# A change to a kernel

A Trainium2 kernel in Tile for eight cores. Each change is traced through the code before it is run; then its result is given, and at the end why.

## The inputs

From the reference program:

~~~python
D_MODEL = 1024
BATCH = 1
SEQ = 2048
DEPTH = 1
SSM_WIDTH = 512
SSM_GROUP = 16
SSM_GROUPS = SSM_WIDTH // SSM_GROUP
SSM_STATE = 64
ATT_HEADS = 8
ATT_HEAD_DIM = 64
ATT_WIDTH = ATT_HEADS * ATT_HEAD_DIM
KV_LATENT = 128
IDX_HEADS = 4
IDX_HEAD_DIM = 64
TOPK_MAX = 256
Q_BLOCK = 128
FFN_HIDDEN = ((-(-8 * D_MODEL // 3) + 255) // 256) * 256
IN_SIZES = (SSM_WIDTH, ATT_WIDTH, KV_LATENT, IDX_HEADS * IDX_HEAD_DIM, IDX_HEAD_DIM, IDX_HEADS, D_MODEL, D_MODEL)
D_IN = sum(IN_SIZES)
EPS = 1e-6
kernel_name = "hybrid_s5_dsa_swiglu_adaln"
~~~

The reference program's inputs, by name, type and shape, before any split over the cores:

~~~text
x: bfloat16 [1, 2048, 1024]
c: bfloat16 [1, 1024]
w_mod: bfloat16 [1, 1024, 6144]
b_mod: bfloat16 [1, 6144]
norm1_g: bfloat16 [1, 1024]
w_in: bfloat16 [1, 1024, 3524]
ssm_a_re: bfloat16 [1, 32, 64]
ssm_a_im: bfloat16 [1, 32, 64]
ssm_log_dt: bfloat16 [1, 32]
ssm_b_re: bfloat16 [1, 32, 64, 16]
ssm_b_im: bfloat16 [1, 32, 64, 16]
ssm_c_re: bfloat16 [1, 32, 16, 64]
ssm_c_im: bfloat16 [1, 32, 16, 64]
ssm_d: bfloat16 [1, 512]
w_ssm_glu: bfloat16 [1, 512, 2048]
b_ssm_glu: bfloat16 [1, 2048]
kv_norm_g: bfloat16 [1, 128]
idx_k_norm_g: bfloat16 [1, 64]
w_uk: bfloat16 [1, 128, 8, 64]
w_uv: bfloat16 [1, 128, 8, 64]
w_attn_proj: bfloat16 [1, 512, 1024]
w_out: bfloat16 [1, 1024, 1024]
norm2_g: bfloat16 [1, 1024]
w_ffn_gate: bfloat16 [1, 1024, 2816]
w_ffn_up: bfloat16 [1, 1024, 2816]
w_ffn_down: bfloat16 [1, 2816, 1024]
final_g: bfloat16 [1024]
~~~

## The kernel

This version passes the check below. Parts that the changes do not touch are left out, as marked.

~~~python
import math
import numpy as np
import concourse.bass as bass
from concourse import mybir
from concourse.replica_groups import PhysicalAddress, get_dma_mask_from_physical, logical_to_physical_core_id
F32 = mybir.dt.float32
BF16 = mybir.dt.bfloat16
F16 = mybir.dt.float16
ACT = mybir.ActivationFunctionType
OP = mybir.AluOpType
AX = mybir.AxisListType
CORES = ("core_a", "core_b", "hbm")
GROUPS = [list(range(8))]
EPS = 1e-6
NEG = -1.0e30
MAGIC = 12582912.0
TWO_PI = 2.0 * math.pi
D, HID, TOPK = 1024, 2816, 256
C_XS, C_Q, C_IX, C_GA = 0, 512, 1024, 1476
N_IX = 452
SPAN = 2.0 ** 13
ACC = 2.0 ** -14
DELTA = SPAN * 2.0 ** -31
QS = 256.0
NEG_S = -3.0 * SPAN
RLB = 5
NIT = 16
NST = 8
NITA = 15
RING = 6
NPRE = 4
NO_A = (4, 13, 14, 15)
def input_shard_spec():
    return {
        "w_mod": (None, None, CORES),
        "b_mod": (None, CORES),
    }
def kernel(tc, ins, outs):
# ... lines 39 to 43 left out
    with st:
# ... lines 45 to 48 left out
        ring = st.enter_context(tc.sbuf_pool(name="ring", bufs=1))
        phase = contextlib.ExitStack()
        st.enter_context(phase)
        def newpool(name):
            phase.close()
            return phase.enter_context(tc.sbuf_pool(name=name, bufs=1, reuse_waits="tile"))
        er = newpool("er")
        ps = st.enter_context(tc.psum_pool(name="ps", bufs=4))
        pl = st.enter_context(tc.psum_pool(name="pl", bufs=2))
        def T(shape, dt, name, p=cst, **kw):
            return p.tile(list(shape), dt, name=name, **kw)
        def mmps(name="mm"):
            return ps.tile([128, 512], F32, name=name, tag="mm")
        def allgather(dst, src, stream=None):
            with tc.collective(replica_groups=GROUPS, shared_outs=[dst], sems=1, stream=stream) as cc:
                (r,) = cc.sems
                n = len(src.shape) - 1
                f = " ".join("abcd"[:n])
                inc = cc.remote_dma_broadcast_einops(dst, src, remote_sem=r, repeat=f"R p {f} -> S p R {f}")
                cc.wait_inc(r, inc, acquire=[dst])
        def alltoall(dst, src, stream=None):
            with tc.collective(replica_groups=GROUPS, shared_outs=[dst], sems=1, stream=stream) as cc:
                (r,) = cc.sems
                inc = cc.remote_dma_broadcast_einops(
                    dst, src, remote_sem=r, rearrange="R (S c) f -> S (R c) f", sizes={"S": 8, "R": 8})
                cc.wait_inc(r, inc, acquire=[dst])
        ET = mybir.EngineType
# ... lines 76 to 90 left out
        def wview(name, c0=None, c1=None):
            v = ins[name][0]
            if c0 is not None:
                v = v[:, c0:c1]
            return v.rearrange("(k p) n -> p k n", p=128)
# ... lines 96 to 112 left out
        def bcast(ap_1d, n, name):
            t = T([128, n], BF16, name)
            pool.dma_start(t[:], ap_1d.unsqueeze(0).broadcast_to([128, n]))
            return t
# ... lines 117 to 126 left out
        def rsqrt_pool(dst, src, w):
            pool.tensor_tensor(out=dst, in0=src, in1=mhalf[:, 0:w], op=OP.pow)
        tp = ps.tile([128, 512], BF16, name="tp", tag="mm")
# ... lines 130 to 140 left out
        for acc, n, lv, off in ((accA, 128, lvA, 1024.0), (accB, 256, lval, 0.0)):
            vec.tensor_scalar(acc[:], ddB[:, :, 0:n], lv[:, 0:1], NEG_S * ACC, op0=OP.is_gt, op1=OP.mult)
            dst = ddd if n == 128 else ddB
            vec.tensor_scalar(dst[:], ddB[:, :, 0:n], off, -DELTA * ACC, op0=OP.add, op1=OP.mult)
            vec.tensor_tensor(out=acc[:], in0=acc[:], in1=dst[:], op=OP.add)
        actc = T([128, 3], F32, "actc")
# ... lines 147 to 160 left out
        for kh in range(2):
            pm = pl.tile([128, 1024], F32, name="pm", tag="pb")
# ... lines 163 to 167 left out
        tp2 = ps.tile([128, 512], BF16, name="tp2", tag="mm")
# ... lines 169 to 181 left out
        sq = [T([128, D], BF16, f"sq{t}", er) for t in range(2)]
        act.activation(sq[0][:], x_sb[:, 0, :], ACT.Square, accum_out=ssv[:, 0:1])
        act.activation(sq[1][:], x_sb[:, 1, :], ACT.Square, accum_out=ssv[:, 1:2])
        vec.tensor_scalar(ssv[:], ssv[:], 1.0 / D, EPS, op0=OP.mult, op1=OP.add)
        rs1 = T([128, 2], F32, "rs1")
# ... lines 187 to 190 left out
        def wtile(name, shape, view, after=None):
            t = T(shape, BF16, name, ring, tag="w", bufs=RING)
            if after is not None:
                vec.tensor_copy(t[:, 0, 0:1], after)
            sp.dma_start(t[:], view)
            return t
        pidg = pool.partition_id()
        def mine(name, pat):
            v = ins[name][0].rearrange("(g s) " + pat + " -> s g " + pat, s=8)
            return v[bass.ds(pidg, 1)].rearrange("o g " + pat + " -> (o g) " + pat)
# ... lines 201 to 228 left out
        pts_ = [pl.tile([128, 1024], F32, name="pix", tag="pb") for _ in range(2)]
        trs = {}
        def xtrans(k):
            tx = mmps("tx")
            for k2 in range(2):
                for t in range(2):
                    pe.transpose(tx[:, 256 * k2 + 128 * t:256 * k2 + 128 * t + 128], xn[:, t, 128 * (k + k2):128 * (k + k2) + 128], idf[:])
                trs[k + k2] = tx[:, 256 * k2:256 * k2 + 256]
        def proj(k):
            for t in range(2):
                for i, u in enumerate((uh, ul)):
                    pe.matmul(pts_[t][:, 0:N_IX], lhsT=u[:, k, 128 * t:128 * t + 128], rhs=wix[:, k, :],
                              start=(k == 0 and i == 0), stop=(k == 7 and i == 1))
        for k in range(0, 8, 2):
            xtrans(k)
        for k in range(8):
            ut = T([128, 256], F32, "ut", wk, tag="w", bufs=11)
            act.activation(ut[:], trs[k], ACT.Identity, scale=a1[:, k:k + 1], bias=shift1[:, k:k + 1])
            vec.tensor_copy(uh[:, k, :], ut[:])
            vec.tensor_tensor(out=ul[:, k, :], in0=ut[:], in1=uh[:, k, :], op=OP.subtract)
# ... lines 249 to 258 left out
        svt = ps.tile([128, 512], BF16, name="svt", tag="mm")
# ... lines 260 to 262 left out
        def xs_proj(gp, g2):
            if g2 == 0:
                pxs.append(mmps("px"))
            g = 2 * gp + g2
            for k in range(8):
                pe.matmul(pxs[gp][:, 256 * g2:256 * g2 + 256], lhsT=wxs[:, k, 128 * g:128 * g + 128], rhs=uh[:, k, :], start=(k == 0), stop=(k == 7))
        def xs_copy(gp):
            act.copy(xst[:, 2 * gp:2 * gp + 2, :].rearrange("p a b -> p (a b)"), pxs[gp][:])
# ... lines 271 to 276 left out
        for t in range(2):
            act.activation(jq[:, 0:128], pts_[t][:, 0:128], ACT.Square, scale=128.0 ** -0.5, accum_out=st2[:, t, 0:1])
            act.activation(jq[:, 128:192], pts_[t][:, 384:448], ACT.Square, scale=0.125, accum_out=st2[:, t, 1:2])
        vec.tensor_scalar(st2[:], st2[:], EPS, None, op0=OP.add)
        r2_ = T([128, 2, 2], F32, "r2_")
        rsqrt_pool(r2_[:].rearrange("p a b -> p (a b)"), st2[:].rearrange("p a b -> p (a b)"), 4)
        s8 = T([128, 2, 4], F32, "s8")
        for t in range(2):
            for h in range(4):
                act.activation(jq[:, 0:64], pts_[t][:, 128 + 64 * h:192 + 64 * h], ACT.Square, accum_out=s8[:, t, h:h + 1])
        r8 = T([128, 2, 4], F32, "r8")
        def inv_norm(t):
            vec.tensor_scalar(s8[:, t], s8[:, t], 1e-30, None, op0=OP.add)
            rsqrt_pool(r8[:, t], s8[:, t], 4)
        kth = ps.tile([128, 1024], F16, name="kth", tag="mm")
# ... lines 292 to 300 left out
        KT = T([128, 8, 256], F16, "KT", big, tag="KT")
# ... lines 302 to 305 left out
        cth = ps.tile([128, 1024], F16, name="cth", tag="mm")
# ... lines 307 to 320 left out
        def q_ops(t):
# ... lines 322 to 326 left out
            def tr(src, dst):
                th = ps.tile([128, 512], F16, name="thq", tag="mm")
                for h in range(4):
                    pe.transpose(th[:, 128 * h:128 * h + 128], src[:, h].rearrange("p a b -> p (a b)"), idh[:])
                return lambda: act.copy(dst[:, :, 128 * t:128 * t + 128], th[:].rearrange("p (h q) -> p h q", h=4))
# ... lines 332 to 357 left out
        for t in range(2):
            vec.tensor_scalar(wrow[:, t, :], wa[:, t, :], wsum[:, t:t + 1], SPAN * ACC / QS, op0=OP.mult, op1=OP.mult)
        qb[2]()
        m24 = T([128, 24], BF16, "m24")
# ... lines 362 to 376 left out
        low_edge = [
            lambda: vec.tensor_scalar(wn[:], wrow[:], 0.0, None, op0=OP.min),
            lambda: vec.tensor_reduce(out=lo[:], in_=wn[:], axis=AX.X, op=OP.add),
            lambda: vec.tensor_scalar(lo[:], lo[:], gkm[:, 0:1], 8.02 * QS / ACC, op0=OP.mult, op1=OP.mult),
            lambda: vec.tensor_scalar(m6lo[:, 2], lo[:], -(2.0 ** -10) * SPAN, None, op0=OP.add),
            lambda: vec.tensor_scalar(m6hi[:, 2], lo[:], (1.0 - 2.0 ** -10) * SPAN, None, op0=OP.add)]
        md = newpool("md")
        def pt_(name, shape=(128, 4)):
            return T(list(shape), F32, name, md)
        def ptt(o, a, b, op):
            pool.tensor_tensor(out=o, in0=a, in1=b, op=op)
        def pts(o, a, s1, s2, o1, o2=None):
            if o2 is None:
                pool.tensor_scalar(o, a, s1, None, op0=o1)
            else:
                pool.tensor_scalar(o, a, s1, s2, op0=o1, op1=o2)
        are, aim = svec[:, 0:4], svec[:, 4:8]
# ... lines 394 to 413 left out
        NP = 9
# ... lines 415 to 419 left out
        def outer(o, v, w):
            ptt(o, v.unsqueeze(1).broadcast_to([128, 4, NP]), w.unsqueeze(2).broadcast_to([128, 4, NP]), OP.mult)
# ... lines 422 to 425 left out
        outer(mg[:, 0], nir[:], ar[:])
        outer(mg[:, 1], nio[:, 0:NP], ar[:])
        for kd in (0, 2):
            pool.tensor_copy(ang[:, kd + 1], ang[:, kd])
            pts(ang[:, kd], ang[:, kd], 0.25, None, OP.add)
        angf = ang[:].rearrange("p a g n -> p (a g n)")
        rnd2 = pt_("rnd2", (128, 16 * NP))
        pts(rnd2[:], angf, MAGIC, MAGIC, OP.add, OP.subtract)
        ptt(angf, angf, rnd2[:], OP.subtract)
        lb = pt_("lb", (128, 2, 4))
        lba = pt_("lba", (128, 2, 4))
        pts(lba[:, 1], tau[:], 0.0, None, OP.add)
        pts(lba[:, 0], tau[:], 0.25, None, OP.add)
        lbr = pt_("lbr", (128, 2, 4))
        pts(lbr[:], lba[:], MAGIC, MAGIC, OP.add, OP.subtract)
        ptt(lba[:], lba[:], lbr[:], OP.subtract)
        for g in range(4):
            pts(lng[:, 1, g, :], nio[:], t8[:, g:g + 1], None, OP.mult)
        tiles = ((accA, 128, 1024), (accB, 256, 2048))
        def score(t, s0=0, s1=99):
            step = -1
            acc, n, tot = tiles[t]
            rs_ = 512 // n
            for h, r0 in [(h, r0) for q in range(0, 8, 2 * rs_) for h in range(4) for r0 in (q, q + rs_)]:
                step += 1
                if not s0 <= step < s1:
                    continue
                pi = mmps("pi") if step % 2 == 0 else pl.tile([128, 1024], F32, name="pi", tag="pb")[:, 0:512]
                kr = KT[:, r0:r0 + rs_, 0:n]
                pv = pi if step % 2 else pi[:]
                pe.matmul(pv, lhsT=qhT[:, h, 128 * t:128 * t + 128], rhs=kr, start=True, stop=False)
                pe.matmul(pv, lhsT=qlT[:, h, 128 * t:128 * t + 128], rhs=kr, start=False, stop=True)
                rl = T([128, 512], F32, "rl", md, tag="rl", bufs=RLB)
                act.activation(rl[:], pv, ACT.Relu)
                av = acc[:, r0:r0 + rs_, :].rearrange("p r j -> p (r j)")
                vec.scalar_tensor_tensor(out=av, in0=rl[:], scalar=wrow[:, t, h:h + 1], in1=av, op0=OP.mult, op1=OP.add)
        def tables():
            act.activation(mg[:], mg[:], ACT.Exp)
            act.activation(trg[:].rearrange("p a g n -> p (a g n)"), angf, ACT.Sin, scale=TWO_PI)
            act.activation(lb[:], lba[:], ACT.Sin, scale=TWO_PI)
        trg = pt_("trg", (128, 4, 4, NP))
        crt = pt_("crt", (128, 2, 4, 16))
        crn = pt_("crn", (128, 2, 4, 16))
        def ctab(i):
            tcp = ps.tile([128, 512], BF16, name="tcp", tag="mm")
            pe.transpose(tcp[:, 0:64], crow[:, i].rearrange("p a b -> p (a b)"), idb[0:64, 0:64])
            act.copy(crt[:, i].rearrange("p g c -> p (g c)"), tcp[:, 0:64])
            act.mul(crn[:, i].rearrange("p g c -> p (g c)"), tcp[:, 0:64], -1.0)
        score(0, 0, 2)
        qb_copies = [qb[3](), qb[4]()]
        score(0, 2, 4)
        qb_copies[0]()
        score(0, 4, 6)
        qb_copies[1]()
        score(0, 6)
        score(1, 0, 2)
        xs_copy(1)
        score(1, 2, 6)
        tables()
        score(1, 6, 7)
        ctab(0)
        score(1, 7, 10)
        ctab(1)
        for i, fn in enumerate(low_edge):
            score(1, 10 + i, 11 + i)
            fn()
        score(1, 15, 16)
        accs = [a[:].rearrange("p r j -> p (r j)") for a in (accA, accB)]
        cst_t = lng
        jkA = T([128, 1024], BF16, "jkA", md, tag="rl", bufs=RLB)
        def tiny(name, w=1):
            return T([128, w], F32, name, sml, tag=name, bufs=2)
        def countA(neg_thr, c):
            act.activation(jkA[:], accs[0], ACT.Sign, scale=1.0 / ACC, bias=neg_thr, accum_out=c)
        cs2 = T([128, 2, 2], F32, "cs2", sml)
        for e in range(2):
            countA(nedge[:, e:e + 1], cs2[:, e, 0:1])
        act.activation(lng[:, 0], lng[:, 1], ACT.Identity, bias=actc[:, 0:1])
        lnrs = {}
        for hf in (0, 1):
            lnrs[hf] = T([128, 4, 256], F32, f"lnr{hf}", md, tag=("lnr", "Ep")[hf])
            act.activation(lnrs[hf][:], lng[:, hf], ACT.Identity, bias=actc[:, 1:2])
            act.activation(lnrs[hf][:], lnrs[hf][:], ACT.Identity, bias=actc[:, 2:3])
        for hf in range(2):
            ptt(trg[:, 2 * hf:2 * hf + 2], trg[:, 2 * hf:2 * hf + 2], mg[:, hf].unsqueeze(1).broadcast_to([128, 2, 4, NP]), OP.mult)
        ptt(lb[:], lb[:], mg[:, 1, :, 1].unsqueeze(1).broadcast_to([128, 2, 4]), OP.mult)
        m8 = pt_("m8")
        pool.tensor_copy(m8[:], mg[:, 1, :, 8])
        den = pt_("den")
        tq = pt_("tq")
        ptt(den[:], are, are, OP.mult)
        ptt(tq[:], aim, aim, OP.mult)
        ptt(den[:], den[:], tq[:], OP.add)
        pool.tensor_tensor(out=den[:], in0=den[:], in1=mone[:], op=OP.pow)
        lm1 = pt_("lm1")
        pts(lm1[:], lb[:, 0], -1.0, None, OP.add)
        cre = pt_("cre")
        cim = pt_("cim")
        ptt(cre[:], lm1[:], are, OP.mult)
        ptt(tq[:], lb[:, 1], aim, OP.mult)
        ptt(cre[:], cre[:], tq[:], OP.add)
        ptt(cre[:], cre[:], den[:], OP.mult)
        ptt(cim[:], lb[:, 1], are, OP.mult)
        ptt(tq[:], lm1[:], aim, OP.mult)
        ptt(cim[:], cim[:], tq[:], OP.subtract)
        ptt(cim[:], cim[:], den[:], OP.mult)
        def bc16(a):
            return a.unsqueeze(2).broadcast_to([128, 4, 16])
        bbr = pt_("bbr", (128, 4, 16))
        bbi = pt_("bbi", (128, 4, 16))
        tb = pt_("tb", (128, 4, 16))
        ptt(bbr[:], br[:], bc16(cre[:]), OP.mult)
        ptt(tb[:], bi[:], bc16(cim[:]), OP.mult)
        ptt(bbr[:], bbr[:], tb[:], OP.subtract)
        ptt(bbi[:], bi[:], bc16(cre[:]), OP.mult)
        ptt(tb[:], br[:], bc16(cim[:]), OP.mult)
        ptt(bbi[:], bbi[:], tb[:], OP.add)
        WET = T([128, 4, 8, 16], BF16, "WET", md)
        WSWT = T([128, 4, 8, 16], BF16, "WSWT", md)
        WY = T([128, 4, 9, 16], BF16, "WY", md)
        WY2 = T([128, 4, 9, 16], BF16, "WY2", md)
        def pair(dst, n, terms, op):
            os_ = []
            for q, (kd, coef) in enumerate(terms):
                o = T([128, 4, 9, 16], F32, f"pr{q}", md, tag=f"pr{q}")
                ptt(o[:, :, 0:n, :], coef.unsqueeze(2).broadcast_to([128, 4, n, 16]),
                    trg[:, kd, :, 0:n].unsqueeze(3).broadcast_to([128, 4, n, 16]), OP.mult)
                os_.append(o[:, :, 0:n, :])
            ptt(dst[:], os_[0], os_[1], op)
        pair(WET, 8, ((0, bbr[:]), (1, bbi[:])), OP.subtract)
        X = T([128, 4, 256], BF16, "X", big, tag="X")
        alltoall(X[:].rearrange("p g j -> p (g j)"), xst[:].rearrange("p g j -> p (g j)"))
        pair(WSWT, 8, ((1, bbr[:]), (0, bbi[:])), OP.add)
        for hf in (0, 1):
            ptt(lng[:, hf], lng[:, hf], lnrs[hf][:], OP.subtract)
        pair(WY, 9, ((2, crt[:, 0]), (3, crt[:, 1])), OP.subtract)
        def f_cst():
            act.activation(cst_t[:], lng[:], ACT.Sin, scale=TWO_PI)
        CTt, STt = cst_t[:, 0], cst_t[:, 1]
        wide = T([128, 2048], F32, "wide", md)
        w16 = wide[:].bitcast(F16)
        y16, j16 = w16[:, 0:2048], w16[:, 2048:4096]
        def countB(thr, c):
            vec.tensor_scalar(j16, y16, thr, None, op0=OP.is_ge, op1=OP.add, accum_out=c)
        wukT = T([128, 4, 128], BF16, "wukT", md)
        qT = T([128, 4, 256], F16, "qT", md, tag="zc")
        qlat = T([128, 8, 256], F16, "qlat", big)
        qlv = qlat[:].rearrange("p (a b) j -> p a b j", b=2)
        def f_wuk():
            tw = ps.tile([128, 512], BF16, name="tw", tag="mm")
            for hp in range(4):
                pe.transpose(tw[:, 128 * hp:128 * hp + 128], wuk[:, 128 * hp:128 * hp + 128], idb[:])
            act.copy(wukT[:].rearrange("p a b -> p (a b)"), tw[:])
        def f_q(gp):
            pq = mmps("pq")
            for g2 in range(2):
                hp = 2 * gp + g2
                for k in range(8):
                    pe.matmul(pq[:, 256 * g2:256 * g2 + 256], lhsT=wq[:, k, 128 * hp:128 * hp + 128], rhs=uh[:, k, :],
                              start=(k == 0), stop=(k == 7))
            act.copy(qT[:, 2 * gp:2 * gp + 2, :].rearrange("p a b -> p (a b)"), pq[:])
        def f_ql(h2, hh):
            pa = mmps("pqa")
            for i in range(2):
                hp = 2 * hh + i
                pe.matmul(pa[:, 256 * i:256 * i + 256], lhsT=wukT[64 * h2:64 * h2 + 64, hp, :],
                          rhs=qT[64 * h2:64 * h2 + 64, hp, :], start=True, stop=True)
            act.mul(qlv[:, 2 * hh:2 * hh + 2, h2, :], pa[:].rearrange("p (a j) -> p a j", a=2), 0.125)
# ... lines 594 to 596 left out
        def f_gmm(i):
            pgs[i] = pg = pl.tile([128, 1024], F32, name="pg", tag="pb")
            for f in range(4):
                for k in range(8):
                    pe.matmul(pg[:, 256 * f:256 * f + 256], lhsT=wg[i][:, k, 128 * f:128 * f + 128], rhs=uh[:, k, :],
                              start=(k == 0), stop=(k == 7))
        def f_gev(i):
            dst = (sga, sgb)[i // 2]
            act.activation(dst[:, 4 * (i % 2):4 * (i % 2) + 4, :].rearrange("p a b -> p (a b)"), pgs[i][:], ACT.Sigmoid)
        gbc = T([128, 3, D], BF16, "gbc", big)
        mrow = T([24, 128], BF16, "mrow")
        def f_row():
            tpm = ps.tile([128, 512], BF16, name="tpm", tag="mm")
            pe.transpose(tpm[0:24, 0:128], m24[:], idb[:])
            act.copy(mrow[:], tpm[0:24, 0:128])
            scr = nc.dram_tensor("gate_rows", [3, D], BF16).ap()
            sp.dma_start(scr.rearrange("i (k p) -> (i k) p", p=128), mrow[:])
            sp.dma_start(gbc[:], scr.unsqueeze(0).broadcast_to([128, 3, D]))
        wes = {}
        def f_we(src, nm):
            dst = T([128, 4, 128], BF16, nm, md, tag="wsw" if nm == "WSW" else nm)
            wes[nm] = dst
            tt_ = ps.tile([128, 512], BF16, name="tt_", tag="mm")
            for g in range(4):
                pe.transpose(tt_[:, 128 * g:128 * g + 128], src[:, g].rearrange("p l c -> p (l c)"), idb[:])
            act.copy(dst[:].rearrange("p g m -> p (g m)"), tt_[:])
        ss = {}
        WT = T([128, 4, 128], BF16, "WT", md)
        def f_toep():
            fpad = T([128, 4, 240], BF16, "fpad", md)
            ypad = T([128, 4, 256], BF16, "ypad", md)
            ss["pads"] = (fpad, ypad)
            pair(WY2, 9, ((3, crn[:, 0]), (2, crn[:, 1])), OP.add)
            pool.memset(fpad[:], 0.0)
            pool.memset(ypad[:], 0.0)
            ss["dgd"] = dgd = T([128, 4, 128], BF16, "dgd", md, tag="dgd")
            for g in range(4):
                pts(dgd[:, g, :], idf[:], svec[:, 8 + g:9 + g], None, OP.mult)
            pool.tensor_copy(fpad[:, :, 112:128], WET[:, :, 7, :])
            pool.tensor_copy(ypad[:, :, 128:256], WY[:, :, 0:8, :].rearrange("p g l c -> p g (l c)"))
        def f_ptz():
            (fpad, ypad), dgd = ss["pads"], ss["dgd"]
            ptz = pl.tile([128, 1024], F32, name="ptz", tag="pb")
            for g in range(4):
                for l in range(8):
                    pe.matmul(ptz[:, 128 * g:128 * g + 128], lhsT=fpad[:, g, 112 - 16 * l:240 - 16 * l],
                              rhs=ypad[:, g, 128 - 16 * l:256 - 16 * l], start=(l == 0), stop=False)
                pe.matmul(ptz[:, 128 * g:128 * g + 128], lhsT=idb[:], rhs=dgd[:, g, :], start=False, stop=True)
            act.copy(WT[:].rearrange("p g m -> p (g m)"), ptz[:, 0:512])
        def f_ep(gp):
            if gp == 0:
                ss["Ep"] = T([128, 4, 256], F32, "Ep", md, tag="Ep")
                ss["Zs"] = T([128, 4, 256], F32, "Zs", md, tag="lnr")
                pool.memset(ss["Zs"][:, :, 0:1], 0.0)
            pe1, pe2 = mmps("pe1"), mmps("pe2")
            for g2 in range(2):
                g = 2 * gp + g2
                pe.matmul(pe1[:, 256 * g2:256 * g2 + 256], lhsT=wes["WE"][:, g, :], rhs=X[:, g, :], start=True, stop=True)
                pe.matmul(pe2[:, 256 * g2:256 * g2 + 256], lhsT=wes["WSW"][:, g, :], rhs=X[:, g, :], start=True, stop=True)
            sl = slice(2 * gp, 2 * gp + 2)
            t1 = T([128, 512], F32, "t1", md, tag="rl", bufs=RLB)
            ev = ss["Ep"][:, sl].rearrange("p a b -> p (a b)")
            vec.tensor_tensor(out=ev, in0=pe1[:], in1=CTt[:, sl].rearrange("p a b -> p (a b)"), op=OP.mult)
            vec.tensor_tensor(out=t1[:], in0=pe2[:], in1=STt[:, sl].rearrange("p a b -> p (a b)"), op=OP.mult)
            ptt(ev, ev, t1[:], OP.add)
        def f_zs(gp):
            Ep, Zs = ss["Ep"], ss["Zs"]
            for g in (2 * gp, 2 * gp + 1):
                vec.tensor_tensor_scan(out=Zs[:, g, 1:256], data0=m8[:, g:g + 1].broadcast_to([128, 255]), data1=Ep[:, g, 0:255],
                                       initial=0.0, op0=OP.mult, op1=OP.add)
            if gp == 0:
                ss["zc"] = T([128, 4, 256], BF16, "zc", md, tag="zc")
                ss["zsn"] = T([128, 4, 256], BF16, "zsn", md, tag="zsn")
                pool.memset(ss["zc"][:, :, 0:1], 0.0)
                pool.memset(ss["zsn"][:, :, 0:1], 0.0)
            sl = slice(2 * gp, 2 * gp + 2)
            ptt(ss["zc"][:, sl, 1:256], Zs[:, sl, 1:256], CTt[:, sl, 0:255], OP.mult)
            ptt(ss["zsn"][:, sl, 1:256], Zs[:, sl, 1:256], STt[:, sl, 0:255], OP.mult)
        gy = T([128, 4, 256], BF16, "gy", big, tag="xst")
        def f_y(gp):
            py = mmps("py")
            for g2 in range(2):
                g = 2 * gp + g2
                o = py[:, 256 * g2:256 * g2 + 256]
                pe.matmul(o, lhsT=WT[:, g, :], rhs=X[:, g, :], start=True, stop=False)
                pe.matmul(o, lhsT=WY[:, g, 1:9, :].rearrange("p l c -> p (l c)"), rhs=ss["zc"][:, g, :], start=False, stop=False)
                pe.matmul(o, lhsT=WY2[:, g, 1:9, :].rearrange("p l c -> p (l c)"), rhs=ss["zsn"][:, g, :], start=False, stop=True)
            act.activation(gy[:, 2 * gp:2 * gp + 2, :].rearrange("p a b -> p (a b)"), py[:], ACT.Gelu_apprx_tanh)
        from functools import partial as P_
        fill = {0: [f_row, f_wuk], 1: [P_(f_we, WET, "WE")], 2: [P_(f_we, WSWT, "WSW")], 3: [P_(f_q, 0)], 4: [f_cst, P_(f_q, 1)],
                5: [P_(f_ql, 0, 0)], 6: [P_(f_ql, 0, 1), f_toep, P_(f_gmm, 0)], 7: [P_(f_ep, 0), P_(f_ql, 1, 0), P_(f_ql, 1, 1), P_(f_gmm, 1)],
                8: [P_(f_ep, 1), P_(f_gev, 0)], 9: [P_(f_gmm, 2)], 10: [P_(f_zs, 0), P_(f_gev, 1)],
                11: [P_(f_zs, 1), P_(f_gmm, 3)], 12: [P_(f_gev, 2)],
                13: [f_ptz, P_(f_gev, 3)], 14: [P_(f_y, 0)], 15: [P_(f_y, 1)]}
        ttA = tiny("ttA")
        vec.tensor_scalar(y16, accs[1], 1.0 / ACC, None, op0=OP.mult)
        for e in range(2):
            countB(edges[e], cs2[:, e, 1:2])
        ge, lt_ = tiny("ge", 4), tiny("lt_", 4)
        lo2, hi2, wd2 = (tiny(nm, 2) for nm in ("lo2", "hi2", "wd2"))
        csf = cs2[:].rearrange("p e t -> p (e t)")
        vec.tensor_tensor(out=lt_[:], in0=csf, in1=cut4[:], op=OP.is_lt)
        vec.tensor_tensor(out=ge[:], in0=csf, in1=cut4[:], op=OP.is_ge)
        for m6_, on, big_ in ((m6lo, lt_, NEG), (m6hi, ge, -NEG)):
            vec.scalar_tensor_tensor(out=m6_[:, 0:2].rearrange("p e t -> p (e t)"), in0=on[:], scalar=big_, in1=edge4[:], op0=OP.mult, op1=OP.add)
        vec.tensor_reduce(out=lo2[:], in_=m6lo[:].rearrange("p e t -> p t e"), axis=AX.X, op=OP.max)
        vec.tensor_reduce(out=hi2[:], in_=m6hi[:].rearrange("p e t -> p t e"), axis=AX.X, op=OP.min)
        vec.tensor_tensor(out=wd2[:], in0=hi2[:], in1=lo2[:], op=OP.subtract)
        wts = [T([128, NIT + 1], F32, f"wt{t}", sml, bufs=1) for t in range(2)]
        wt1 = wts[1]
        tt1 = tiny("ttB")
        vec.scalar_tensor_tensor(out=tt1[:], in0=wd2[:, 1:2], scalar=0.5, in1=lo2[:, 1:2], op0=OP.mult, op1=OP.add)
        vec.scalar_tensor_tensor(out=ttA[:], in0=wd2[:, 0:1], scalar=-0.5, in1=lo2[:, 0:1], op0=OP.mult, op1=OP.subtract)
        for t in (1, 0):
            vec.tensor_scalar(wts[t][:], pw2[:], wd2[:, t:t + 1], 0.5, op0=OP.mult, op1=OP.mult)
        loB = None
        state = [[ttA, wts[0], None], [tt1[:], wt1]]
        itA = [0]
        def stepA_count():
            state[0][2] = tiny("cA")
            countA(state[0][0][:, 0:1], state[0][2][:])
        def stepA_less():
            wt = state[0][1]
            dl = tiny("dlA")
            vec.tensor_scalar(dl[:], state[0][2][:], cuts[0], wt[:, itA[0]:itA[0] + 1], op0=OP.is_lt, op1=OP.mult)
            state[0][2] = dl
            itA[0] += 1
        def stepA_move():
            if itA[0] < NITA:
                nt = tiny("ntA")
                vec.scalar_tensor_tensor(out=nt[:], in0=state[0][2][:], scalar=state[0][1][:, itA[0]:itA[0] + 1], in1=state[0][0][:],
                                         op0=OP.subtract, op1=OP.add)
                state[0][0] = nt
        for i in range(NIT):
            tt, wt = state[1]
            ib = i % NST
            ix = ib if ib == NST - 1 else ib + 1
            c = tiny("cB")
            countB(tt, c[:])
            stepping = i not in NO_A and itA[0] < NITA
            if stepping:
                stepA_count()
            dl = tiny("dlB")
            vec.tensor_scalar(dl[:], c[:], cuts[1], wt[:, ib:ib + 1], op0=OP.is_ge, op1=OP.mult)
            if stepping:
                stepA_less()
            tn = tiny("ttB")
            vec.scalar_tensor_tensor(out=tn[:], in0=dl[:], scalar=wt[:, ix:ix + 1], in1=tt, op0=OP.subtract, op1=OP.add)
            state[1][0] = tn[:]
            if stepping:
                stepA_move()
            if ib == NST - 1:
                th_ = tiny("thB")
                vec.tensor_scalar(th_[:], tn[:], wt[:, ib:ib + 1], None, op0=OP.add)
                if loB is None:
                    ta = tiny("taB")
                    vec.scalar_tensor_tensor(out=ta[:], in0=tn[:], scalar=-1.0, in1=th_[:], op0=OP.mult, op1=OP.max)
                    th_ = ta
                fz = tiny("fzB")
                vec.tensor_scalar(fz[:], th_[:], 2.0 ** -10, 2.0 ** -23, op0=OP.mult, op1=OP.add)
                l2 = tiny("l2B")
                if loB is None:
                    vec.tensor_tensor(out=l2[:], in0=tn[:], in1=fz[:], op=OP.subtract)
                else:
                    vec.scalar_tensor_tensor(out=l2[:], in0=tn[:], scalar=fz[:, 0:1], in1=loB, op0=OP.subtract, op1=OP.add)
                w2 = tiny("w2B")
                vec.scalar_tensor_tensor(out=w2[:], in0=fz[:], scalar=2.0, in1=wt[:, ib:ib + 1], op0=OP.mult, op1=OP.add)
                if i + 1 < NIT:
                    wt = T([128, NIT + 1], F32, "wtB", sml, bufs=1)
                    vec.tensor_scalar(wt[:], pw2[:], w2[:, 0:1], 0.5, op0=OP.mult, op1=OP.mult)
                    loB = l2[:]
                    vec.tensor_scalar(y16, accs[1], 1.0 / ACC, loB, op0=OP.mult, op1=OP.subtract)
                    state[1] = [wt[:, 0:1], wt]
                else:
                    state[1] = [l2, w2]
            for fn in fill.get(i, ()):
                fn()
        mbA = T([128, 1024], BF16, "mbA", big)
        mbB = T([128, 2048], BF16, "mbB", big)
        mbs = (mbA, mbB)
        counts = {}
        def finish(t):
            tot = 1024 * (t + 1)
            if t == 0:
                loA = tiny("loA")
                vec.scalar_tensor_tensor(out=loA[:], in0=state[0][0][:], scalar=-1.0, in1=state[0][2][:], op0=OP.mult, op1=OP.subtract)
                state[0] = [loA, state[0][1][:, NITA - 1:NITA]]
            lo, wd_ = state[t]
            nhi = tiny(f"nhi{t}")
            vec.tensor_scalar(nhi[:], lo[:], -1.0, wd_[:, 0:1], op0=OP.mult, op1=OP.subtract)
            hi = tiny(f"hi{t}")
            vec.tensor_scalar(hi[:], lo[:], wd_[:, 0:1], ACC, op0=OP.add, op1=OP.mult)
            low = tiny(f"low{t}")
            vec.scalar_tensor_tensor(out=low[:], in0=wd_[:, 0:1], scalar=-0.5, in1=lo[:], op0=OP.mult, op1=OP.add)
            c = tiny(f"ch{t}", t + 1)
            def count(i):
                jk = jkA if t == 1 else T([128, 1024], BF16, "jkC", at, tag="hn", bufs=2)
                act.activation(jk[:], accs[t][:, 1024 * i:1024 * i + 1024], ACT.Sign, scale=1.0 / ACC, bias=nhi[:, 0:1], accum_out=c[:, i:i + 1])
            counts[t] = count
            if t == 1:
                y = wide
                vec.scalar_tensor_tensor(out=y[:], in0=accs[t], scalar=hi[:, 0:1], in1=accs[t], op0=OP.is_ge, op1=OP.subtract, reverse1=True)
            else:
                y = T([128, 1024], F32, "yA", big, tag="KT")
                pool.tensor_scalar(y[:], accs[t], hi[:, 0:1], NEG, op0=OP.is_ge, op1=OP.mult)
                pool.tensor_tensor(out=y[:], in0=y[:], in1=accs[t], op=OP.add)
            yield
            if t == 0:
                count(0)
            rk = tiny(f"rk{t}")
            pool.tensor_scalar(rk[:], c[:, 0:1], -1.0, 2.0 * TOPK - 2.5 - tot, op0=OP.mult, op1=OP.add)
            if t == 1:
                pool.tensor_tensor(out=rk[:], in0=rk[:], in1=c[:, 1:2], op=OP.subtract)
            pool.tensor_scalar(rk[:], rk[:], 16.0, None, op0=OP.min)
            oh = tiny(f"oh{t}", 9)
            pool.tensor_scalar(oh[:], idx9[:], rk[:, 0:1], None, op0=OP.subtract)
            pool.tensor_tensor(out=oh[:], in0=oh[:], in1=oh[:], op=OP.mult)
            if t == 0:
                yield
            v9 = tiny(f"v9{t}", 9)
            vec.memset(v9[:, 8:9], NEG)
            vec.max(out=v9[:, 0:8], in_=y[:, 0:tot])
            yield
            thr = tiny(f"thr{t}")
            sel = tiny(f"sel{t}", 9)
            vec.scalar_tensor_tensor(out=sel[:], in0=oh[:], scalar=1.0, in1=v9[:], op0=OP.is_lt, op1=OP.mult, accum_out=thr[:])
            if t == 0:
                yield
            vec.scalar_tensor_tensor(out=thr[:], in0=low[:], scalar=ACC, in1=thr[:], op0=OP.mult, op1=OP.max)
            if t == 0:
                yield
            vec.tensor_scalar(mbs[t][:], accs[t], thr[:, 0:1], NEG, op0=OP.is_lt, op1=OP.mult)
        stepA_count()
        finB = finish(1)
        next(finB)
        counts[1](0)
        counts[1](1)
        warm = tiny("warm")
        act.activation(warm[:], mhalf[:, 0:1], ACT.Exp)
        stepA_less()
        stepA_move()
        wglu = [wtile(f"wglu{i}", [128, 2, 2048], wview("w_ssm_glu")[:, 2 * i:2 * i + 2, :]) for i in range(2)]
        wap = wtile("wap", [128, 4, 1024], wview("w_attn_proj"))
        wo = [wtile(f"wo{i}", [128, 4, 1024], wview("w_out")[:, 4 * i:4 * i + 4, :]) for i in range(2)]
        GY = T([128, 4, 256], BF16, "GY", big, tag="X")
        alltoall(GY[:].rearrange("p g j -> p (g j)"), gy[:].rearrange("p g j -> p (g j)"))
        yss = T([128, 8, 256], BF16, "yss", big)
        hb = T([128, 8], F32, "hb")
        pool.tensor_scalar(hb[:], pvec[:, 38:46], 0.5, None, op0=OP.mult)
        next(finB)
        def glu(f):
            pv = mmps("pv")
            for half in range(2):
                for g in range(4):
                    c0 = 1024 * half + 128 * f
                    pe.matmul(pv[:, 256 * half:256 * half + 256], lhsT=wglu[g // 2][:, g % 2, c0:c0 + 128], rhs=GY[:, g, :],
                              start=(g == 0), stop=(g == 3))
            sg = T([128, 256], F32, "sg", wk, tag="w", bufs=11)
            act.activation(sg[:], pv[:, 256:512], ACT.Tanh, scale=0.5, bias=hb[:, f:f + 1])
            sv = T([128, 256], F32, "sv", wk, tag="w", bufs=11)
            act.activation(sv[:], pv[:, 0:256], ACT.Identity, bias=pvec[:, 30 + f:31 + f])
            svs[f] = (sg, sv)
        svs = {}
        def glu_gate(f):
            sg, sv = svs.pop(f)
            pool.tensor_scalar(sg[:], sg[:], 0.5, 0.5, op0=OP.mult, op1=OP.add)
            pool.tensor_tensor(out=sv[:], in0=sg[:], in1=sv[:], op=OP.mult)
            pool.tensor_tensor(out=yss[:, f, :], in0=sv[:], in1=sga[:, f, :], op=OP.mult)
        def logits_half(n, hf):
            t, h = heads[n]
            w = (128, 256)[t]
            rsl = 512 // w
            pb = pl.tile([128, 1024], F32, name="pb", tag="pb")
            for q2 in range(2):
                r0 = (hf * 2 + q2) * rsl
                pe.matmul(pb[:, 512 * q2:512 * q2 + 512], lhsT=qlat[:, h, 128 * t:128 * t + 128],
                          rhs=cT[:, r0:r0 + rsl, 0:w], start=True, stop=True)
            hs[n].setdefault("pb", []).append(pb)
        heads = [(t, h) for t in (1, 0) for h in range(8)]
        hs = [{} for _ in heads]
        logits_half(0, 0)
        logits_half(0, 1)
        for f in range(4):
            glu(f)
            glu_gate(f)
            if f == 1:
                stepA_count()
        for _ in finB:
            pass
        stepA_less()
        stepA_move()
        for f in range(4, 8):
            glu(f)
            if f == 5:
                stepA_count()
        at = newpool("at")
        attT = T([128, 4, 256], BF16, "attT", big)
        pairs, oTs = {}, {}
        def a_mask(n):
            t, h = heads[n]
            o = hs[n]["o"] = 1024 * (n % 2) if t == 0 else 0
            ng = hs[n - 1]["ng"] if o else T([128, 2048], F32, "ng", at, tag="ng", bufs=2)
            m0 = -NEG
            for hf, pb in enumerate(hs[n]["pb"]):
                m1 = T([128, 1], F32, "m1", sml, tag="m1", bufs=6)
                vec.tensor_tensor_reduce(out=ng[:, o + 1024 * hf:o + 1024 * hf + 1024], in0=pb[:], in1=mbs[t][:, 1024 * hf:1024 * hf + 1024],
                                         scale=-1.0, scalar=m0, op0=OP.add, op1=OP.min, accum_out=m1[:])
                m0 = m1[:, 0:1]
            hs[n].update(ng=ng, m=m0)
        def a_exp(n):
            t, h = heads[n]
            tot = 1024 * (t + 1)
            if n % 2 == 0:
                pairs[n // 2] = dict(Z=T([128, 2], F32, "Z", sml, tag="Z", bufs=3), PT=T([128, 16, 2, 128], F16, "PT", at, tag="PT", bufs=2))
            o = hs[n]["o"]
            P = hs[n - 1]["P"] if o else T([128, 2048], F16, "P", at, tag="P", bufs=2)
            act.activation(P[:, o:o + tot], hs[n]["ng"][:, o:o + tot], ACT.Exp, scale=-1.0, bias=hs[n]["m"],
                           accum_out=pairs[n // 2]["Z"][:, n % 2:n % 2 + 1])
            hs[n]["P"] = P
        def a_trans(n):
            t, h = heads[n]
            hs[n]["tr"] = []
            for k8 in range(t + 1):
                tr = ps.tile([128, 8, 128], F16, name="tr", tag="mm")
                o = hs[n]["o"] + 1024 * k8
                for j in range(8):
                    pe.transpose(tr[:, j, :], hs[n]["P"][:, o + 128 * j:o + 128 * j + 128], idh[:])
                hs[n]["tr"].append(tr)
        def a_evict(n, dve=False):
            t, h = heads[n]
            for k8, tr in enumerate(hs[n]["tr"]):
                o = pairs[n // 2]["PT"][:, 8 * k8:8 * k8 + 8, n % 2, :]
                if dve or (k8 if t == 1 else n % 2) == 0:
                    vec.tensor_copy(o, tr[:])
                else:
                    act.copy(o, tr[:])
        def a_sums(p):
            z = pairs[p]
            vec.reciprocal(z["Z"][:], z["Z"][:])
            dgz = T([128, 2, 128], F16, "dgz", sml)
            for i in range(2):
                pool.tensor_scalar(dgz[:, i, :], idh[:], z["Z"][:, i:i + 1], None, op0=OP.mult)
            z["dgz"] = dgz
        def a_bcast(p):
            z = pairs[p]
            z["pz"] = pz = mmps("pz")
            pe.matmul(pz[:, 0:256], lhsT=ones_h[:], rhs=z["dgz"][:].rearrange("p h q -> p (h q)"), start=True, stop=True)
            z["zb"] = T([128, 256], F32, "zb", at, tag="zb", bufs=2)
        def a_zcopy(p):
            z = pairs[p]
            act.copy(z["zb"][:], z["pz"][:, 0:256])
        def a_values(p):
            t = heads[2 * p][0]
            z = pairs[p]
            nkt = 8 * (t + 1)
            z["po"] = po = mmps("po")
            for kt in range(nkt):
                cw = cN[:, kt, 0, :] if t == 0 else cN[:, kt // 2, kt % 2, :]
                pe.matmul(po[:, 0:256], lhsT=cw, rhs=z["PT"][:, kt].rearrange("p h q -> p (h q)"), start=(kt == 0), stop=(kt == nkt - 1))
        def a_scale(p):
            t = heads[2 * p][0]
            z = pairs[p]
            if t not in oTs:
                oTs[t] = T([128, 8, 128], F16, "oT", at, tag="oT", bufs=2)
            zb = z["zb"]
            h0 = heads[2 * p][1]
            vec.tensor_tensor(out=oTs[t][:, h0:h0 + 2, :].rearrange("p h q -> p (h q)"), in0=z["po"][:, 0:256], in1=zb[:], op=OP.mult)
        def a_out(t):
            pu = mmps("pu")
            for h in range(8):
                pe.matmul(pu[64 * (h % 2):64 * (h % 2) + 64, 128 * (h // 2):128 * (h // 2) + 128],
                          lhsT=wuv[:, 64 * h:64 * h + 64], rhs=oTs[t][:, h, :], start=True, stop=True)
            act.copy(attT[:, :, 128 * t:128 * t + 128], pu[:].rearrange("p (a q) -> p a q", a=4))
        mg_ = T([128, 8, 256], BF16, "mrg", at)
        h = T([128, 2, D], F32, "h", big, tag="accB")
        u2s = [T([128, 4, 256], BF16, "u2a", big, tag="KT"), T([128, 4, 256], BF16, "u2b", big, tag="qhl")]
        def u2(k, c0, c1):
            return u2s[k // 4][:, k % 4, c0:c1]
        ms = {}
        def f32tmp():
            return T([128, 1024], F32, "tg", at, tag="tg")
        def m_pp(t):
            ms["pp"] = {f: mmps("pp") for f in ((0, 4, 6) if t == 0 else (0, 4))}
            for f in range(8):
                f0 = max(i for i in ms["pp"] if i <= f)
                for k in range(4):
                    pe.matmul(ms["pp"][f0][:, 128 * (f - f0):128 * (f - f0) + 128], lhsT=wap[:, k, 128 * f:128 * f + 128], rhs=attT[:, k, 128 * t:128 * t + 128],
                              start=(k == 0), stop=(k == 3))
        def m_mix(t):
            tmp = f32tmp()
            ts_ = slice(128 * t, 128 * t + 128)
            tv = tmp[:].rearrange("p (f q) -> p f q", f=8)
            for i, pp in ms["pp"].items():
                n = 4 if i == 0 or t == 1 else 2
                fs = slice(i, i + n)
                vec.tensor_tensor(out=tv[:, fs], in0=pp[:, 0:128 * n].rearrange("p (f q) -> p f q", f=n), in1=sgb[:, fs, ts_], op=OP.mult)
                (pool if i == 0 or t == 1 else vec).tensor_tensor(out=mg_[:, fs, ts_], in0=tv[:, fs], in1=yss[:, fs, ts_], op=OP.add)
        def m_wo(t, c0, c1):
            b0 = 512 * (c0 // 512) if t == 1 else c0
            if c0 == b0:
                ms[t, b0] = pl.tile([128, 1024], F32, name="pw", tag="pb") if t == 1 else mmps("pw")
            for k in range(8):
                pe.matmul(ms[t, b0][:, c0 - b0:c1 - b0], lhsT=mg_[:, k, 128 * t:128 * t + 128],
                          rhs=wo[k // 4][:, k % 4, c0:c1], start=(k == 0), stop=(k == 7))
        def m_res(t, c0, c1):
            if c0 == 0:
                ms["v", t] = T([128, 2], F32, "r2v", sml, tag=f"r2v{t}")
            cs = slice(c0, c1)
            vec.tensor_tensor(out=h[:, t, cs], in0=ms[t, c0][:, 0:c1 - c0], in1=gbc[:, 0, cs], op=OP.mult)
            (pool if t == 1 else vec).tensor_tensor(out=h[:, t, cs], in0=h[:, t, cs], in1=x_sb[:, t, cs], op=OP.add)
        def m_sq(t, q, c0, c1):
            sqh = T([128, 768], BF16, "sqh", at, tag="sqh")
            act.activation(sqh[:, 0:c1 - c0], h[:, t, c0:c1], ACT.Square, scale=D ** -0.5, accum_out=ms["v", t][:, q:q + 1])
        def m_norm(t):
            v = ms["v", t]
            vec.tensor_scalar(v[:, 0:1], v[:, 0:1], v[:, 1:2], EPS, op0=OP.add, op1=OP.add)
            r = T([128, 1], F32, "r2", sml, tag=f"r2r{t}")
            rsqrt_pool(r[:], v[:, 0:1], 1)
            hn = T([128, D], BF16, "hn", at, tag="hn", bufs=2)
            if t == 1:
                act.activation(hn[:], h[:, t, :], ACT.Copy, scale=r[:, 0:1])
            else:
                vec.tensor_scalar(hn[:], h[:, t, :], r[:, 0:1], None, op0=OP.mult)
            ms["hn"] = hn
        def m_u2t(t):
            ms["tu"] = []
            for a in range(2):
                tu = ps.tile([128, 512], BF16, name="tu", tag="mm")
                for k in range(4):
                    pe.transpose(tu[:, 128 * k:128 * k + 128], ms["hn"][:, 512 * a + 128 * k:512 * a + 128 * k + 128], idb[:])
                ms["tu"].append(tu)
        def m_u2e(t):
            for k in range(8):
                o, i_ = u2(k, 128 * t, 128 * t + 128), ms["tu"][k // 4][:, 128 * (k % 4):128 * (k % 4) + 128]
                if (k >= 4) != (t == 1):
                    act.activation(o, i_, ACT.Identity, scale=a2[:, k:k + 1], bias=shift2[:, k:k + 1])
                else:
                    vec.tensor_scalar(o, i_, a2[:, k:k + 1], shift2[:, k:k + 1], op0=OP.mult, op1=OP.add)
        def gup(ch):
            w = T([128, 2, 8, 256], BF16, "wgu", ring, tag="w", bufs=RING)
            sp.dma_start(w[:, 0], wgv[:, :, 256 * ch:256 * ch + 256])
            sp.dma_start(w[:, 1], wuv_[:, :, 256 * ch:256 * ch + 256])
            return w
        wgu = []
        for s in range(16):
            p = s // 2 - 2 if s % 2 == 0 and 4 <= s else None
            if s == 12:
                a_out(1)
            a_mask(s)
            if s == 1:
                stepA_less()
                finA = finish(0)
                next(finA)
            if s >= 1:
                a_exp(s - 1)
            if s % 2 == 1 and 5 <= s:
                a_zcopy((s - 5) // 2)
            if s == 2:
                next(finA)
            if s >= 2:
                a_trans(s - 2)
            if s + 1 < 16:
                logits_half(s + 1, 0)
            if p is not None:
                a_values(p)
                a_bcast(p)
            if s + 1 < 8:
                logits_half(s + 1, 1)
            if s == 12:
                m_pp(1)
            if s % 2 == 1 and 5 <= s:
                a_scale((s - 5) // 2)
            if s % 2 == 1 and 3 <= s:
                a_sums((s - 3) // 2)
            if 3 <= s <= 6:
                glu_gate(s + 1)
            if 4 <= s <= 7:
                next(finA, None)
            if s >= 2:
                a_evict(s - 2)
            if s == 13:
                m_mix(1)
            if s in (9, 10, 11):
                wgu.append(gup(s - 9))
        a_exp(15)
        m_wo(1, 0, 128)
        a_trans(14)
        m_wo(1, 128, 256)
        a_values(6)
        a_evict(14, dve=True)
        a_trans(15)
        a_bcast(6)
        a_zcopy(6)
        a_sums(7)
        a_evict(15, dve=True)
        a_scale(6)
        m_wo(1, 256, 384)
        silu = tiny("warm2")
        act.activation(silu[:], mhalf[:, 0:1], ACT.Silu)
        a_values(7)
        a_bcast(7)
        a_zcopy(7)
        m_wo(1, 384, 512)
        a_scale(7)
        m_wo(1, 512, 768)
        a_out(0)
        m_res(1, 0, 512)
        m_sq(1, 0, 0, 512)
        m_wo(1, 768, 1024)
        m_pp(0)
        m_res(1, 512, 1024)
        m_sq(1, 1, 512, 1024)
        m_mix(0)
        m_norm(1)
        hid1 = T([128, 2 * NPRE, 128], BF16, "hid1", big, tag="xst")
        def ffn1(i):
            pf = mmps("pf")
            for q in range(2):
                for k in range(8):
                    pe.matmul(pf[:, 128 * q:128 * q + 128], lhsT=wgu[i // 2][:, q, k, 128 * (i % 2):128 * (i % 2) + 128],
                              rhs=u2(k, 128, 256), start=(k == 0), stop=(k == 7))
            sl_ = T([128, 256], F32, "sl_", wk, tag="w", bufs=11)
            act.activation(sl_[:, 0:128], pf[:, 0:128], ACT.Silu)
            act.copy(sl_[:, 128:256], pf[:, 128:256])
            pool.tensor_tensor(out=hid1[:, i, :], in0=sl_[:, 0:128], in1=sl_[:, 128:256], op=OP.mult)
        wgu.append(gup(3))
        m_wo(0, 0, 512)
        m_u2t(1)
        m_wo(0, 512, 1024)
        m_res(0, 0, 512)
# ... lines 1127 to 1173 left out
        def tail(t, ob):
# ... lines 1175 to 1178 left out
            for i, (c0, c1) in enumerate(cols[t]):
# ... lines 1180 to 1183 left out
                if i >= n - 2:
                    a = 0 if i == n - 2 else c0
                    act.activation(sqt[:, 0:c1 - a], h[:, t, a:c1], ACT.Square, scale=D ** -0.5, accum_out=v[:, i - n + 2:i - n + 3])
                (vec if i == n - 1 else pool).tensor_tensor(out=hf[:, cs], in0=h[:, t, cs], in1=gbc[:, 2, cs], op=OP.mult)
            vec.tensor_scalar(v[:, 0:1], v[:, 0:1], v[:, 1:2], EPS, op0=OP.add, op1=OP.add)
            r = T([128, 1], F32, "r3", sml, tag=f"r3r{t}")
            rsqrt_pool(r[:], v[:, 0:1], 1)
            for i, o in enumerate(ob):
                src = hf[:, osz[t] * i:osz[t] * i + osz[t]]
                if i % 2:
                    act.activation(o[:], src, ACT.Copy, scale=r[:, 0:1])
                else:
                    vec.tensor_scalar(o[:], src, r[:, 0:1], None, op0=OP.mult)
        recs = [T([128, D // osz[t], 7, osz[t]], BF16, f"rec{t}", lt) for t in range(2)]
        obs = [[T([128, osz[t]], BF16, f"ob{t}{q}", lt) for q in range(D // osz[t])] for t in range(2)]
        def phys(arm, r):
            return logical_to_physical_core_id(arm.logical - arm.logical % 8 + r, arm.node_id_4)
# ... lines 1201 to 1223 left out
~~~

## The check

Each version is built for the chip and then run in the instruction-level simulator with its race detector on. The run must end, and the outputs must be finite and agree with the reference within bounds. A version can fail by a data race, a semaphore race, a deadlock, NaN or inf, wrong values, a read of memory that it has not written, or a refusal by the build. The simulator fills memory that was never written with NaN and refuses most reads of bytes that still belong to an earlier tile. Tile gives a tile its slot at its first write; tiles of one tag take their slots in the order in which the code first writes them, while other ready work may be reordered; a deadlock over slots is found when the kernel is built. The race detector takes semaphore waits and drains, with what follows from them, as order. Queue order serves between TensorE's matmuls and transposes, except in the row-tile case below; on another engine it does not order a compute instruction's write after an earlier compute instruction's read, whatever the distance. It also counts as data races, when nothing orders them, two engines on one PSUM bank and 32-partition quadrant, reads included; two matmuls from different row tiles of one tiling mode into one bank and quadrant; and two Pool instructions in which different Q7 cores both read or both write the same 16 partitions, the cores being counted from each operand's start partition. A wait on an engine's compute instruction covers its earlier compute instructions. Most reads of SBUF or PSUM bytes last written under another tensor's name are refused, padding included.

## Change 1, to the kernel above

~~~diff
--- before.py
+++ after.py
@@ -887,8 +887,6 @@
         stepA_move()
         for f in range(4, 8):
             glu(f)
-            if f == 5:
-                stepA_count()
         at = newpool("at")
         attT = T([128, 4, 256], BF16, "attT", big)
         pairs, oTs = {}, {}
@@ -1043,15 +1041,17 @@
             if s == 12:
                 a_out(1)
             a_mask(s)
-            if s == 1:
+            if s == 2:
                 stepA_less()
                 finA = finish(0)
                 next(finA)
             if s >= 1:
                 a_exp(s - 1)
+            if s == 1:
+                stepA_count()
             if s % 2 == 1 and 5 <= s:
                 a_zcopy((s - 5) // 2)
-            if s == 2:
+            if s == 3:
                 next(finA)
             if s >= 2:
                 a_trans(s - 2)
~~~

### Trace

1. The hunks, in order.
- Hunk 1 removes `if f == 5: stepA_count()` from the `for f in range(4, 8)` loop. It touches `cA` (sml, 2 bufs), `jkA` (md, tag "rl") and `accs[0]`, all before `newpool("at")`.
- Hunk 2a moves `stepA_less()`, `finA = finish(0)` and `next(finA)` from s == 1 to s == 2.
- Hunk 2b adds `stepA_count()` at s == 1, after `a_exp(0)`.
- Hunk 2c moves the second `next(finA)` from s == 2 to s == 3.

2. Is the number of bisection steps for A still 15? In the 16-trip loop, `i not in NO_A` excludes 4, 13, 14 and 15, which leaves 12 steps. The count before `finish(1)` is the 13th and the one at f == 1 is the 14th, each followed by less and move. The moved count is the 15th, and its `stepA_less` reads `wt[:, 14:15]` of a 17-column tile and sets `itA[0]` to 15. `finish(0)` then reads `wt[:, NITA - 1:NITA]`, the same column. This closes.

3. Does `stepA_less` find the new count? After step 14, `state[0][2]` is `dlA` and `state[0][0]` is the last `ntA`. At s == 1 the count sets `state[0][2] = tiny("cA")` and reads `ntA` as bias. At s == 2 less reads that `cA` and stores a `dlA`, and `finish(0)` subtracts it. `cA` and `dlA` have two slots each, and their earlier tiles have had their last readers. The names and values line up.

4. Do the generator's stages still precede the mask's use?
- s = 2 writes `y` and stops at the first yield.
- s = 3 runs `count(0)`, `rk` and `oh`.
- s = 4 runs `v9` and `vec.max`.
- s = 5 runs `sel`.
- s = 6 updates `thr`.
- s = 7 writes `mbs[0]`.

Heads 0 to 7 have t = 1, so the first reader of `mbs[0]` is `a_mask(8)` at s = 8. `next(finA, None)` at s = 4 finds `finA` defined. The tile `jkC` (tag "hn") is allocated at s = 3, and `hn` in `m_norm(1)` comes after the loop. This chain is sound.

5. Are the operands of the added ACTIVATE legal? It reads `accs[0]` in SBUF with a [128, 1] bias and writes a bf16 junk tile and a [128, 1] accumulator. The Trainium skill (ScalarE: Activation LUTs) gives ACTIVATE scale, bias and an accumulator output. It also says cheap functions appear in every table set; whether Sign is among them only affects load time, since a pass places any load that is needed.

6. Where does the junk output go? `countA` has `act.activation(jkA[:], accs[0], ACT.Sign, ...)`, and `jkA = T([128, 1024], BF16, "jkA", md, tag="rl", bufs=RLB)` lives in pool md. `newpool` begins with `phase.close()`. The line `at = newpool("at")` follows the second glu loop, so md closes there and its space goes to at. Every earlier `jkA` writer stands before that line: the two edge counts, the 12 loop steps, the count before `finish(1)`, `counts[1]`, the f == 1 count, and the removed f == 5 count.

7. Is the new writer also before it? No. It stands in the `for s in range(16)` loop, after `at` has been opened and after `a_mask(0)`, `a_mask(1)` and `a_exp(0)` have used `ng`, `P` and `PT` from at. The 2 KiB per partition of `jkA` is then named through a closed pool. The t = 0 branch of `finish` avoids this: `jk = jkA if t == 1 else T([128, 1024], BF16, "jkC", at, ...)` takes its junk from at. No printed line reopens md.

8. Could the late write be ordered safely? A release that depends on all accessors could include this count, and the count depends only on `ntA`, `accA` and a `cA` slot, not on an at tile. It could then be scheduled before the overlapping at tile's first write, and nothing would break. If instead the close ends `jkA`'s lifetime, the write lands on at bytes. A later read of that at tile meets bytes last written under `jkA`, and ACT's junk is unordered with VectorE's accesses to `ng`. Which at tile overlaps cannot be formed from the printed lines.

9. Weighing: the step count, the state chain and the yields hold. The one fault is the write to `jkA` after its pool has closed. The likeliest forecast is a refusal over bytes that belong to another tile. A data race on the same bytes comes next, then a slot deadlock at build. A pass remains possible if the release stretches to the late accessor.

Verdict before the run: it reads memory that it has not written, or goes out of bounds (chance of passing: 25 in 100).

### Result

The version deadlocked.

~~~text
concourse.bass_interp.DeadlockException: Deadlock detected!
Tile pb_1593 (needed by I-1594, InstMatmult from kernel.py::872) is waiting for a slot of tag 'pb' (without tag= or offset=, a tile's tag is its name) of pool 'pl' (bufs=2); all of that tag's slots are held by pb_1446, pb_1449.
Tile wgu_2397 (needed by I-2398, InstDMACopy from kernel.py::1035) is waiting for a slot of tag 'w' of pool 'ring' (bufs=6); all of that tag's slots are held by wap_1422, wgu_1999, wgu_2039, wgu_2067, wo0_1424, wo1_1426.
If the tiles on a line above must be live at the same time, raise bufs= for their tag or give some of them another tag.
Core 0, ins I-1579, BassTilePoolBoundary (release boundary of pool md) from kernel.py::53 deadlocked waiting for instruction I-1609, InstActivation from kernel.py::499 to complete in instruction I-1579
Core 0, ins I-1579, BassTilePoolBoundary (release boundary of pool md) from kernel.py::53 deadlocked waiting for instruction I-5425, BassTileRelease from test.py::544 to start in instruction I-1579
Core 0, ins I-1580, BassTilePoolBoundary (alloc boundary of pool at) from kernel.py::54 deadlocked waiting for instruction I-1579, BassTilePoolBoundary (release boundary of pool md) from kernel.py::53 to start in instruction I-1580
Core 0, ins I-1590, InstCustomDveAnt from kernel.py::900 deadlocked waiting for instruction I-1580, BassTilePoolBoundary (alloc boundary of pool at) from kernel.py::54 to complete in instruction I-1590
Core 0, ins I-1592, InstCustomDveAnt from kernel.py::900 deadlocked waiting for instruction I-1590, InstCustomDveAnt from kernel.py::900 to complete in instruction I-1592
Core 0, ins I-1592, InstCustomDveAnt from kernel.py::900 deadlocked waiting for instruction I-1580, BassTilePoolBoundary (alloc boundary of pool at) from kernel.py::54 to complete in instruction I-1592
Core 0, ins I-1595, InstMatmult from kernel.py::872 deadlocked waiting for instruction I-1594, InstMatmult from kernel.py::872 to start in instruction I-1595
[cut]
~~~

## Trying a fix

Trace step 7 names the fault. I-1609 is its late `countA` write; md's release I-1579 waits for it, at's allocation I-1580 for that release, and `a_mask`'s I-1590 for I-1580. The added count needs junk from at, as `jkC` has; the tag `hn` has slots.

~~~diff
--- before.py
+++ after.py
@@ -496,6 +496,6 @@
         def tiny(name, w=1):
             return T([128, w], F32, name, sml, tag=name, bufs=2)
-        def countA(neg_thr, c):
-            act.activation(jkA[:], accs[0], ACT.Sign, scale=1.0 / ACC, bias=neg_thr, accum_out=c)
+        def countA(neg_thr, c, jk=jkA):
+            act.activation(jk[:], accs[0], ACT.Sign, scale=1.0 / ACC, bias=neg_thr, accum_out=c)
         cs2 = T([128, 2, 2], F32, "cs2", sml)
         for e in range(2):
@@ -713,7 +713,7 @@
         state = [[ttA, wts[0], None], [tt1[:], wt1]]
         itA = [0]
-        def stepA_count():
+        def stepA_count(jk=jkA):
             state[0][2] = tiny("cA")
-            countA(state[0][0][:, 0:1], state[0][2][:])
+            countA(state[0][0][:, 0:1], state[0][2][:], jk)
         def stepA_less():
             wt = state[0][1]
@@ -1049,5 +1049,5 @@
                 a_exp(s - 1)
             if s == 1:
-                stepA_count()
+                stepA_count(T([128, 1024], BF16, "jkD", at, tag="hn", bufs=2))
             if s % 2 == 1 and 5 <= s:
                 a_zcopy((s - 5) // 2)
~~~

With `jkD` in at, no printed access to `jkA` follows the close of md, so the release no longer waits on work behind at's allocation. Tag `hn` keeps two slots of the same size and is written in the order `jkD`, `jkC`, then the two `hn` tiles, with each junk tile dead early. The `pb` and `wgu` waits should clear as consequences. The mask is still finished at s == 7, before `a_mask(8)`. A hidden slot conflict is the remaining risk. Chance of passing: 90 in 100.

The patched version passed the check.

The pass confirms that the s == 1 count with its junk in at no longer blocks md's release, and that the `pb` and `wgu` waits go with it; the patched version was not run on a chip. The patch cures the fault for the check and keeps the whole change. It makes `jkD` share the two `hn` slots. That two `hn` tiles follow rests partly on left-out lines. No other printed call needs mending.

## Why change 1 failed

The deciding rule, read from the message: the release boundary of a closed pool waits for every access to its tiles, later-traced ones included, and the allocation of the next pool on its bytes waits for that boundary. What holds the count itself back is cut from the message, so the printed part does not close the cycle; the passing patch shows that the count's access to `jkA` is part of it. Before the change, the last count, at f == 5, stood ahead of `newpool("at")`.

On a chip. The build stops while the instructions are being ordered, so no program exists and nothing reaches a chip.

The trace in hindsight. Steps 6 and 7 found the right line. Step 8 went wrong in what follows from it. It noted that a release "could include this count", then held that the count "could then be scheduled before the overlapping at tile's first write, and nothing would break", and otherwise that "the write lands on at bytes". The first branch has the release wait for the count, but it takes the count to depend "only on `ntA`, `accA` and a `cA` slot" and so to be free to run first. Neither branch considered that the late access would itself be held up while the boundary waits for it.

The printed code gave the hint: in `newpool`, `phase.close()` stands directly before `enter_context`, and users of at are traced before the count. The claim that the junk is "unordered with VectorE's accesses to `ng`" is also wrong: the message shows the mask instructions, which write `ng`, waiting through the boundaries for that activation.

Step 7 also counts `PT` among the tiles already used, but `a_exp(0)` only makes that tile, and `a_evict(0)` at s == 2 is its first writer. From step 8, step 9 ranked bytes of another tile first and the deadlock third. It also held a pass possible "if the release stretches to the late accessor"; the release did stretch to it, and the build deadlocked. The patched version, which changes only where the junk goes, passed, so the step count, the state chain and the yields of steps 2 to 4 held.

To carry over. When a call moves past the point where a pool is closed and its space reopened, check every tile it touches, junk outputs held by a closure included. An access to the old pool's tile behind users of the new pool can deadlock the build, because the release boundary waits for that access.
